# A change to a kernel

A Trainium2 kernel in raw Bass. Each change is traced through the code before it is run; then its result is given, and at the end why.

## The inputs

From the reference program:

~~~python
D_MODEL = 1024
BATCH = 1
SEQ = 256
DEPTH = 2
N_MIXERS = 3
RET_HEADS = 4
RET_QK_DIM = D_MODEL // RET_HEADS
RET_V_DIM = 2 * D_MODEL // RET_HEADS
RET_CHUNK = 256
S5_WIDTH = D_MODEL
S5_GROUP = 16
S5_GROUPS = S5_WIDTH // S5_GROUP
S5_STATE = 64
S5_CHUNK = 1024
S5_DT_MIN = 1e-3
S5_DT_MAX = 1e-1
MOBA_HEADS = 8
MOBA_HEAD_DIM = D_MODEL // MOBA_HEADS
MOBA_BLOCK = 256
MOBA_TOPK = 3
MOBA_Q_CHUNK = 32
D_FF = 3584
N_EXPERTS = 8
TOP_K = 2
MOE_BLOCK = 256
NORM_EPS = 1e-6
NEG_INF = -1e30
kernel_name = 'hybrid_retention_s5_moba_moe_trunk'
~~~

The reference program's inputs, by name, type and shape:

~~~text
x: float32 [1, 256, 1024]
norm_mix: float32 [2, 1024]
norm_ffn: float32 [2, 1024]
norm_final: float32 [1024]
ret_w_in: float32 [1, 1024, 6144]
ret_gn: float32 [1, 2048]
ret_w_out: float32 [1, 2048, 1024]
s5_w_in: float32 [1, 1024, 1024]
s5_a_re: float32 [1, 64, 64]
s5_a_im: float32 [1, 64, 64]
s5_log_step: float32 [1, 64]
s5_b_re: float32 [1, 64, 64, 16]
s5_b_im: float32 [1, 64, 64, 16]
s5_c_re: float32 [1, 64, 16, 64]
s5_c_im: float32 [1, 64, 16, 64]
s5_d: float32 [1, 1024]
s5_w_out: float32 [1, 1024, 2048]
moba_w_in: float32 [0, 1024, 3072]
moba_w_out: float32 [0, 1024, 1024]
ffn_w_gate: float32 [1, 1024, 3584]
ffn_w_up: float32 [1, 1024, 3584]
ffn_w_down: float32 [1, 3584, 1024]
moe_router: float32 [1, 1024, 8]
moe_w_gate: float32 [1, 8, 1024, 3584]
moe_w_up: float32 [1, 8, 1024, 3584]
moe_w_down: float32 [1, 8, 3584, 1024]
~~~

## The kernel

This version passes the check below. Parts that the changes do not touch are left out, as marked.

~~~python
import math
from contextlib import ExitStack
import numpy as np
import concourse.bass as bass
from concourse import mybir
F32 = mybir.dt.float32
F32R = mybir.dt.float32r
I32 = mybir.dt.int32
ALU = mybir.AluOpType
ACT = mybir.ActivationFunctionType
AX_X = mybir.AxisListType.X
P = 128
D = 1024
SEQ = 256
TT = SEQ // P
KT = D // P
# ... lines 17 to 23 left out
KEPT = SEQ // STEP
QUARTERS = 4
QPAIRS = PAIRS // QUARTERS
# ... lines 27 to 31 left out
EXPERTS = 8
SLOTS = P
UNIT = 2048
RAW = 6
SPLIT = 3
# ... lines 37 to 45 left out
MOE_U0 = S5_U0 + S5_IN_UNITS + S5_OUT_UNITS
# ... lines 47 to 115 left out
def trunk(nc, A, consts, out):
    with ExitStack() as ctx:
        def sem(name):
            return ctx.enter_context(nc.semaphore(name))
# ... lines 120 to 123 left out
        w_hi = place("weights_hi", [SPLIT, UNIT], F32R, 49152)
        w_lo = place("weights_lo", [SPLIT, UNIT], F32R, 73728)
        cst = place("constants", [C_LOADED], F32, 98304)
        SMALL = 98304 + 4 * C_LOADED
        H_OFF = SMALL + 5120
        resid = place("residual", [TT, D], F32, H_OFF)
        hn = place("normed_rows", [TT, D], F32, H_OFF + 8192)
        xt_hi = place("x_transposed_hi", [KT, SEQ], F32R, H_OFF + 16384)
        xt_lo = place("x_transposed_lo", [KT, SEQ], F32R, H_OFF + 24576)
        K_OFF = H_OFF + 32768
        cos_t = place("cos_table", [QUARTERS, QPAIRS * KEPT], F32, K_OFF)
        sin_t = place("sin_table", [QUARTERS, QPAIRS * KEPT], F32, K_OFF + 8192)
# ... lines 136 to 170 left out
        scan = place("scan", [2, QPAIRS * KEPT], F32, 8192)
        scan_tmp = place("scan_tmp", [QPAIRS * KEPT], F32, 12288)
        turned = place("turned", [QPAIRS * KEPT], F32, 14336)
# ... lines 174 to 181 left out
        hn_t = place("rows_transposed", [TT, KT, P], F32, K_OFF + 4096)
# ... lines 183 to 223 left out
        router = small("router", [KT, EXPERTS])
        logit = small("logits", [TT, EXPERTS])
# ... lines 226 to 231 left out
        r_exp = small("exp", [TT, EXPERTS])
        neg_top = small("neg_top", [TT])
# ... lines 234 to 248 left out
        PS = ctx.enter_context(nc.psum_tensor("PS", [P, 8, 512], F32))
# ... lines 250 to 261 left out
        def out_bank(tt, dh):
            return 4 + 2 * tt + dh
# ... lines 264 to 268 left out
        used = sem("units_used")
# ... lines 270 to 274 left out
        gains_t = sem("gains_transposed")
        gains_ready = sem("gains_ready")
        a_landed = sem("s5_a_landed")
        bc_landed = sem("s5_b_landed")
        cin_landed = sem("s5_c_landed")
# ... lines 280 to 290 stand in the diff
        rstd_done = sem("rstd_done")
        hn0_ready = sem("normed0_ready")
        hn1_ready = sem("normed1_ready")
        xt_done = sem("x_transposed")
        xhi_ready = sem("x_hi_ready")
# ... lines 296 to 339 left out
        scans_done = sem("scans_done")
        turned_ready = sem("turned_ready")
        im_part_ready = sem("states_im_part_ready")
        st_re_ready = sem("states_re_ready")
        st_im_ready = sem("states_im_ready")
        sy_done = sem("s5_y_done")
        sy_added = sem("s5_y_added")
        gelu_done = sem("gelu_done")
# ... lines 348 to 353 stand in the diff
        counted = sem("tokens_counted")
        half_gathered = sem("half_gathered")
        half_hi_ready = sem("half_gathered_hi_ready")
        half_lo_ready = sem("half_gathered_lo_ready")
        logits_done = sem("logits_done")
# ... lines 359 to 366 left out
        top_done = sem("top_done")
        exp_done = sem("exp_done")
# ... lines 369 to 394 left out
        last_halves = [(t, dh) for dh in range(2) for t in range(TT)]
        def half_of(rows, t, dh):
            return rows[:, t, dh * 512:dh * 512 + 512]
# ... lines 398 to 436 left out
        def _(sp):
# ... lines 438 to 443 left out
            def load(n, kt, src, e=None):
                if is_spare(n, e):
                    signal = spare_landed[n - SPARE_U0]
                    if n == SPARE_U0:
                        sp.wait_ge(resid_ready, 3)
                        sp.wait_ge(used, MOE_U0)
                else:
                    signal = landed[ring_number(n, e) % RAW]
                    if n >= RAW:
                        last = n - RAW
                        if is_first(e):
                            r = ring_number(n, e) - RAW
                            if is_lent(r):
                                if n == S5_OUT_U0 + RAW - LENT:
                                    sp.wait_ge(bt_done, 2 * QUARTERS)
                                    sp.wait_ge(direct_done, QUARTERS)
                                else:
                                    sp.wait_ge(sy_done, QUARTERS)
# ... lines 462 to 509 left out
            for ready, t in ((out0_ready, 0), (out1_ready, 1)):
                sp.wait_ge(ready, 1)
# ... lines 512 to 514 left out
        def _(pool):
            n_self = [0]
            def link(ins):
                n_self[0] += 1
                ins.then_inc(pool_self, 1)
                pool.wait_ge(pool_self, n_self[0])
            def tt(o, a, b, op):
                link(nc.gpsimd.tensor_tensor(o, a, b, op))
# ... lines 523 to 542 left out
            nc.gpsimd.tensor_tensor(p4[q, :], p4[q, :], p5[q, :], ALU.add).then_inc(den_done, 1)
# ... lines 544 to 546 left out
            mag, cos, sin, f_re, f_im = (par_in[q, i, :] for i in range(5))
# ... lines 548 to 564 left out
            mag, cos, sin, f_re, f_im = (par[:, i, :] for i in range(5))
# ... lines 566 to 602 left out
            x_re, x_im = b_re[:, :, :], b_im[:, :, :]
            wr, wi = f_re, f_im
            for i in range(STEP):
# ... lines 606 to 608 left out
                for dst, x, y, op in ((b_pow[i][0], x_re, x_im, ALU.subtract), (b_pow[i][1], x_im, x_re, ALU.add)):
# ... lines 610 to 612 left out
                    if i == STEP - 1 and op == ALU.add:
                        ins.then_inc(setup_done, 1)
                    else:
                        link(ins)
                x_re, x_im = b_pow[i]
                wr, wi = ab_re[:, :], ab_im[:, :]
            pool.dma_start(router[:, :, :], A["moe_router"][0].rearrange("(k p) e -> p k e", p=P)).then_inc(moe_landed, 16)
# ... lines 620 to 622 left out
            nc.gpsimd.tensor_tensor(router[:, :, :], router[:, :, :],
# ... lines 624 to 626 left out
            pool.wait_ge(used, FFN_U0 + 1)
# ... lines 628 to 633 left out
            for i in range(1, STEP):
                x_re, x_im = (c_pow[:, i - 1, j, :, :] for j in range(2))
                for j, (x, y, op) in enumerate(((x_re, x_im, ALU.add), (x_im, x_re, ALU.subtract))):
# ... lines 637 to 641 left out
                    else:
                        link(ins)
            def pad_b(q):
# ... lines 645 to 647 left out
                m = slice(QPAIRS * q, QPAIRS * (q + 1))
                for g, col in enumerate((C_LOW, C_HIGH)):
                    c = slice(GROUP_W * g, GROUP_W * (g + 1))
# ... lines 651 to 656 left out
            pool.wait_ge(lo_ready, S5_U0 - 1)
            pad_b(0)
            pool.wait_ge(used, S5_U0)
            for i in range(2):
                nc.gpsimd.memset(ct[i][:, :, :, :, :], 0.0).then_inc(ct_zero, 1)
# ... lines 662 to 676 stand in the diff
                tt(four[:, :, :], rows[:, :, 0:4], rows[:, :, 4:8], ALU.add)
                tt(two[:, :, :], four[:, :, 0:2], four[:, :, 2:4], ALU.add)
                tt(o.unsqueeze(2), two[:, :, 0:1], two[:, :, 1:2], ALU.add)
            def both_choices(o, values):
# ... lines 681 to 689 left out
            tt(r_cum[:, :, :], key[:, :, :], first_row, ALU.add)
            ts(row_of[0][:, :, :], r_second[:, :, :], float(ROWS - SLOTS), None, ALU.mult, ALU.bypass)
            tt(r_cum[:, :, :], r_cum[:, :, :], row_of[0][:, :, :], ALU.add)
# ... lines 693 to 705 left out
            link(nc.gpsimd.memset(row_of[0][:, :, LAST:EXPERTS], 0.0))
# ... lines 707 to 731 left out
        def _(act):
            n_self = [0]
            def link(ins):
                n_self[0] += 1
                ins.then_inc(act_self, 1)
                act.wait_ge(act_self, n_self[0])
            def copy(o, i):
                return nc.scalar.activation(o, i, ACT.Copy)
# ... lines 740 to 742 left out
            def split_hi(n, e=None):
# ... lines 744 to 748 left out
                if n >= SPLIT:
                    act.wait_ge(used, count(n - SPLIT + 1, e, FFN_UNITS))
                copy(w_hi[:, n % SPLIT, :], raw_unit(n, e)).then_inc(hi_ready, 1)
            def norm_rows():
# ... lines 753 to 760 left out
                nc.scalar.activation(std[:, :], ssq[:, :], ACT.Sqrt, scale=1.0 / D, bias=eps).then_inc(std_done, 1)
                act.wait_ge(rstd_done, 1)
                nc.scalar.activation(hn[:, 1, :], resid[:, 1, :], ACT.Copy, scale=rstd[:, 1:2]).then_inc(hn1_ready, 1)
            def norm_later(i):
# ... lines 765 to 768 left out
                act.wait_ge(resid_ready, i)
# ... lines 770 to 772 left out
                nc.scalar.activation(std[:, :], ssq[:, :], ACT.Sqrt, scale=1.0 / D, bias=eps).then_inc(std_done, 1)
# ... lines 774 to 783 left out
            def dense():
                for i in range(FFN_UNITS):
                    for s in range(STEPS):
# ... lines 787 to 798 left out
                        if i == f0 + 7:
                            act.wait_ge(mult_done, s + 1)
                            if s > 1:
                                act.wait_ge(used, FFN_U0 + ffn_first(s - 1) + 6)
                            copy(by_f_tile(ht_hi[s % 2]), act_cols).then_inc(act_hi, 1)
                    if i >= AHEAD:
                        split_hi(FFN_U0 + i)
            def ffn(u0, s0, tts, e=None, each=None):
                silu_at = {ffn_first(s) + 4: s for s in range(STEPS)}
                evac_at = {7 if s == 0 else 41 if s == STEPS - 1 else 6 * s + 6: s for s in range(STEPS)}
                for i in range(FFN_UNITS):
                    if i in silu_at:
                        s = s0 + silu_at[i]
                        act.wait_ge(used, count(u0 + ffn_first(silu_at[i]) + 2, e, FFN_UNITS))
# ... lines 813 to 827 left out
            copy(gains[:, :], PS[:, 7, 0:7 * KT]).then_inc(gains_ready, 1)
            act.wait_ge(landed[0], 16)
            copy(w_hi[:, 0, 0:UNIT // 2], raw[:, 0, 0:UNIT // 2]).then_inc(first_hi_half, 1)
            copy(w_hi[:, 0, UNIT // 2:UNIT], raw[:, 0, UNIT // 2:UNIT]).then_inc(hi_ready, 1)
# ... lines 832 to 835 left out
            nc.scalar.activation(dt[q, :], log_step[q, :], ACT.Exp).then_inc(dt_done, 1)
# ... lines 837 to 842 left out
            for h in range(HEADS):
                f0 = ret_first(h)
                last = RET_UNITS if h == HEADS - 1 else ret_first(h + 1)
                for n in range(f0, last):
                    if n == 3:
                        act.wait_ge(ar_done, 1)
                        nc.scalar.activation(par_in[q, 0, :], p1[q, :], ACT.Exp).then_inc(mag_done, 1)
# ... lines 850 to 852 left out
                    if h and n == f0 + 1:
                        act.wait_ge(bn_done, h)
                        nc.scalar.activation(hstd[:, :], bn_a[:, :, 1], ACT.Sqrt, bias=eps).then_inc(hstd_done, 1)
                    if h and n == f0 + 3:
                        evac_yt(h - 1)
                    if n == f0 + 4:
                        act.wait_ge(used, f0 + 2)
                        copy(qk_t[:, :, :, :], PS[:, 0:2, :].rearrange("p a (b c) -> p a b c", b=2)).then_inc(qk_copied, 1)
                    if h and n == f0:
                        act.wait_ge(used, ret_first(h - 1) + 6)
# ... lines 863 to 865 left out
                    if h == 1 and n == f0 + 2:
                        act.wait_ge(par_t, 1)
                        copy(par[:, :, :], PS[:, 4, 0:5 * PAIRS].rearrange("p (a m) -> p a m", a=5)).then_inc(par_ready, 1)
                    if h == HEADS - 1 and n == f0 + 8:
                        act.wait_ge(used, f0 + 6)
                        act.wait_ge(y_normed, h)
                        nc.scalar.activation(gated[:, :, :], PS[:, 0:2, :], ACT.Silu).then_inc(g_silu, 1)
                    if h == HEADS - 1 and n == f0 + 9:
                        act.wait_ge(bn_done, HEADS)
                        nc.scalar.activation(hstd[:, :], bn_a[:, :, 1], ACT.Sqrt, bias=eps).then_inc(hstd_done, 1)
# ... lines 876 to 888 left out
            def copy_b(q, a):
# ... lines 890 to 895 left out
                copy(to, rows).then_inc(bt_copied, 1)
            def pad_c(q):
# ... lines 898 to 901 left out
                for g in range(2):
                    h = slice(STATES * g, STATES * (g + 1))
                    to = ct[q % 2][h, :, :, :, :].rearrange("p i j a (s g n) -> p (i j) (a s) g n", g=2, n=GROUP_W)
                    copy(to[:, :, :, g, :], c_pow[h, :, :, QPAIRS * q:QPAIRS * (q + 1), :].rearrange("p i j m n -> p (i j) m n")
                         ).then_inc(ct_ready, 1)
            def copy_direct(q):
                act.wait_ge(direct_done, q + 1)
                if q > 1:
                    act.wait_ge(sy_done, q - 1)
                rows = PS[:, 3, TERMS:TERMS + QKT * (STEP - 1) * 32].rearrange("p (k n) -> p k n", n=32)
                to = direct[q % 2][:, :, :, :].rearrange("p a i n -> p (a i) n")
                copy(to, rows).then_inc(direct_ready, 1)
            def magnitudes(q):
                c = slice(QPAIRS * q, QPAIRS * (q + 1))
                if q == 0:
                    act.wait_ge(lo_ready, S5_U0 + 2)
                if q > 1:
                    act.wait_ge(scans_done, q - 1)
                copy(mag_t[q % 2][:, :, 1:KEPT], mag4[:, c].unsqueeze(2).to_broadcast([P, QPAIRS, KEPT - 1])).then_inc(mag_ready, 1)
                copy(mag_t[q % 2][:, :, 0:1], cst[:, C_ZERO:C_ZERO + 1].unsqueeze(1).to_broadcast([P, QPAIRS, 1])).then_inc(mag_ready, 1)
            def gelu(q):
                act.wait_ge(sy_added, q + 1)
                k = slice(2 * q, 2 * q + 2)
                nc.scalar.activation(u_t[:, k, :], u_t[:, k, :], ACT.Gelu_apprx_tanh).then_inc(gelu_done, 1)
            def gelu_hi(q):
                act.wait_ge(gelu_done, q + 1)
                act.wait_ge(used, S5_OUT_U0)
                k = slice(2 * q, 2 * q + 2)
                copy(xt_hi[:, k, :], u_t[:, k, :]).then_inc(xhi_ready, 1)
            copy_b(0, 0)
# ... lines 932 to 939 stand in the diff
            copy_direct(1)
            copy_b(1, 1)
            magnitudes(1)
            split_hi(S5_U0 + 4)
            copy_b(2, 0)
            pad_c(2)
            copy_direct(2)
# ... lines 947 to 952 left out
            copy_direct(3)
# ... lines 954 to 962 left out
            for n in range(7, S5_IN_UNITS + S5_OUT_UNITS):
                if n == 10:
                    act.wait_ge(used, S5_U0 + 7)
                    nc.scalar.activation(glu_gate[:, :, :], PS[:, 0:2, :], ACT.Sigmoid).then_inc(glu_sig, 1)
                split_hi(S5_U0 + n)
            split_hi(MOE_U0)
            act.wait_ge(used, S5_U0 + 11)
            act.wait_ge(glu_read, 1)
            nc.scalar.activation(glu_gate[:, :, :], PS[:, 4:6, :], ACT.Sigmoid).then_inc(glu_sig, 1)
            split_hi(MOE_U0 + 1)
            load_sqrt()
            act.wait_ge(resid0_ready, 1)
            nc.scalar.activation(hn[:, 0, :], resid[:, 0, :], ACT.Square, accum_out=ssq[:, 0:1]).then_inc(ssq0_done, 1)
            act.wait_ge(hnt_done, 1)
            copy(hn_t[:, 0, :, :], PS[:, 0:2, :].rearrange("p a (b c) -> p (a b) c", c=P)).then_inc(hnt_copied[0], 1)
            act.wait_ge(resid_ready, 3)
            nc.scalar.activation(hn[:, 1, :], resid[:, 1, :], ACT.Square, accum_out=ssq[:, 1:2]).then_inc(ssq1_done, 1)
# ... lines 980 to 985 stand in the diff
                    ins = nc.scalar.activation(xg_hi[:, kt, :], PS[:, 2 + half, kt % 4 * P:(kt % 4 + 1) * P], ACT.Copy,
                                               scale=gains[:, 3 * KT + kt:3 * KT + kt + 1])
                ins.then_inc(ready, 1)
            split_hi(MOE_U0 + 2)
            def gather_hi(g):
                act.wait_ge(gathered, g)
                copy(xg_hi[:, :, :], PS[:, 2:4, :].rearrange("p a (b c) -> p (a b) c", c=SLOTS)).then_inc(xg_hi_ready, 1)
            def y_out(p, e):
                act.wait_ge(used, count(MOE_U0 + (p * EXPERTS + 1) * FFN_UNITS, e, FFN_UNITS))
                if not (isinstance(e, int) and e == 0 and p == 0):
                    act.wait_ge(y_sent, count(16 + 16 * (EXPERTS - 1) * p, e, 16))
                copy(y_rows[:, 0:512], PS[:, 4, :]).then_inc(y0_copied, 1)
            def last_y_out():
                act.wait_ge(first_half_done, 1)
                act.wait_ge(y_sent, 16 + 16 * LAST)
                copy(y_rows[:, 0:512], PS[:, 4, :]).then_inc(y0_copied, 1)
            def experts(p):
                u0 = MOE_U0 + p * EXPERTS * FFN_UNITS
                if p:
                    gather_hi(EXPERTS * p + 1)
                    for i in range(AHEAD):
                        split_hi(u0 + i)
                def expert(e, first, last):
# ... lines 1009 to 1019 stand in the diff
                    ffn(u0, STEPS * (1 + EXPERTS * p), 1, e, each)
                    if not last:
                        gather_hi(count(EXPERTS * p + 2, e, 1))
                        for i in range(AHEAD):
                            split_hi(u0 + FFN_UNITS + i, e)
# ... lines 1025 to 1038 left out
            for i, (t, dh) in enumerate(last_halves):
                act.wait_ge(sum_ready, i + 1)
                nc.scalar.activation((slot_rows, back[0][0])[t][:, dh * 512:dh * 512 + 512], half_of(resid, t, dh), ACT.Square,
                                     accum_out=ssq_half[:, dh, t:t + 1]).then_inc(squares_done, 1)
            act.wait_ge(rest_ready, 1)
            act.wait_ge(squares_done, 4)
            for t in range(TT):
                ins = nc.scalar.activation(std[:, t:t + 1], ssq_half[:, 1, t:t + 1], ACT.Sqrt, scale=1.0 / D,
                                           bias=first_mean[:, t:t + 1])
# ... lines 1048 to 1052 left out
        def _(dve):
            n_self = [0]
            def link(ins):
                n_self[0] += 1
                ins.then_inc(dve_self, 1)
                dve.wait_ge(dve_self, n_self[0])
            def tt(o, a, b, op):
                return nc.vector.tensor_tensor(o, a, b, op)
            def split_lo(n, e=None):
                dve.wait_ge(hi_ready, count(n + 1, e, FFN_UNITS))
                tt(w_lo[:, n % SPLIT, :], raw_unit(n, e), w_hi[:, n % SPLIT, :].bitcast(F32),
# ... lines 1064 to 1072 left out
            def norm_later(i, n):
                dve.wait_ge(part_done, 2 * i - 1)
                tt(resid[:, 0, :], resid[:, 0, :], PS[:, 4:6, :].rearrange("p a b -> p (a b)"), ALU.add).then_inc(sum0_ready, 1)
                dve.wait_ge(part_done, 2 * i)
                tt(resid[:, 1, 0:512], resid[:, 1, 0:512], PS[:, 6, :], ALU.add)
                dve.wait_ge(used, n)
                tt(resid[:, 1, 512:D], resid[:, 1, 512:D], PS[:, 7, :], ALU.add).then_inc(resid_ready, 1)
# ... lines 1080 to 1102 left out
            def dense():
                for i in range(FFN_UNITS):
                    for s in range(STEPS):
                        f0 = ffn_first(s)
                        if i == f0 + 4:
                            dve.wait_ge(used, FFN_U0 + f0 + 2)
# ... lines 1109 to 1114 left out
                        if i == f0 + 6:
                            dve.wait_ge(silu_done, s + 1)
                            dve.wait_ge(used, FFN_U0 + f0 + 4)
# ... lines 1118 to 1131 left out
            def ffn(u0, s0, tts, e=None, each=None):
                mult_at = {ffn_first(s) + 6: s for s in range(STEPS)}
                evac_at = {7 if s == 0 else 41 if s == STEPS - 1 else 6 * s + 6: s for s in range(STEPS)}
                for i in range(FFN_UNITS):
                    if i in mult_at:
                        s = s0 + mult_at[i]
                        dve.wait_ge(silu_done, count(s + 1, e, STEPS))
                        dve.wait_ge(used, count(u0 + ffn_first(mult_at[i]) + 4, e, FFN_UNITS))
# ... lines 1140 to 1192 left out
            for h in range(HEADS):
                f0 = ret_first(h)
                last = RET_UNITS if h == HEADS - 1 else ret_first(h + 1)
                for n in range(f0, last):
# ... lines 1197 to 1205 left out
                    if n == f0 + 6 and h:
                        dve.wait_ge(used, f0 + 4)
# ... lines 1208 to 1214 left out
                if h == 0:
                    dve.wait_ge(used, f0 + 4)
# ... lines 1217 to 1228 left out
            def add_y(q):
                dve.wait_ge(sy_done, q + 1)
                for a in range(QKT):
                    k = QKT * q + a
                    ins = nc.vector.scalar_tensor_tensor(out=u_t[:, k, :], in0=u_t[:, k, :], scalar=d_skip[:, k:k + 1],
                                                         in1=PS[:, 5, a * SEQ:(a + 1) * SEQ], op0=ALU.mult, op1=ALU.add)
                ins.then_inc(sy_added, 1)
            def gelu_lo(q):
                k = slice(2 * q, 2 * q + 2)
                dve.wait_ge(xhi_ready, 3 * (KT // 2) + q + 1)
                tt(xt_lo[:, k, :], u_t[:, k, :], xt_hi[:, k, :].bitcast(F32), ALU.subtract).then_inc(xlo_ready, 1)
            def by_strip(t):
                return t.rearrange("p (a i s) -> p a i s", a=QKT, i=4)
            def states_of(q, within=None):
                cos, sin = cos_t[:, q, :], sin_t[:, q, :]
                re, im, tmp = scan[:, 0, :], scan[:, 1, :], scan_tmp[:, :]
# ... lines 1245 to 1247 left out
                tt(by_strip(re), bu_re, by_strip(cos), ALU.mult)
                link(tt(by_strip(im), bu_im, by_strip(sin), ALU.mult))
                link(tt(re, re, im, ALU.add))
                tt(by_strip(im), bu_im, by_strip(cos), ALU.mult)
                tt(by_strip(tmp), bu_re, by_strip(sin), ALU.mult).then_inc(bu_read, 1)
                dve.wait_ge(bu_read, q + 1)
                link(tt(im, im, tmp, ALU.subtract))
                dve.wait_ge(mag_ready, 2 * q + 2)
                for j in range(2):
                    ins = nc.vector.tensor_tensor_scan(scan[:, j, :], mag_t[q % 2][:, :, :].rearrange("p m s -> p (m s)"),
                                                       scan[:, j, :], 0.0, ALU.mult, ALU.add)
                ins.then_inc(scans_done, 1)
                dve.wait_ge(scans_done, q + 1)
                if q >= 2:
                    dve.wait_ge(sy_done, q - 1)
                x_re, x_im = (states[q % 2][:, j, :] for j in range(2))
                tt(x_re, re, cos, ALU.mult)
                if within:
# ... lines 1266 to 1276 stand in the diff
                tt(u_t[:, 2 * c:2 * c + 2, :], u, row, ALU.mult).then_inc(u_copied, 1)
            scale_u(0)
            split_lo(S5_U0 + 2)
            states_of(0, lambda: scale_u(1))
# ... lines 1281 to 1297 left out
            for n in range(7, S5_IN_UNITS + S5_OUT_UNITS):
                if n == 11:
                    dve.wait_ge(glu_sig, 1)
                    dve.wait_ge(used, S5_U0 + 8)
                    link(tt(glu_out[:, :, :], glu_gate[:, :, :], PS[:, 2:4, :], ALU.mult))
                    tt(resid[:, :, 0:512], resid[:, :, 0:512], glu_out[:, :, :], ALU.add).then_inc(glu_read, 1)
                split_lo(S5_U0 + n)
            for i in range(2):
# ... lines 1306 to 1317 stand in the diff
            dve.wait_ge(c2_landed, 16)
            dve.wait_ge(logits_done, 1)
            for t in range(TT):
                link(nc.vector.tensor_scalar(logit[:, t, :], PS[:, 6, t * EXPERTS:(t + 1) * EXPERTS], rstd[:, t:t + 1], None,
                                             ALU.mult))
            for t in range(TT):
                ins = nc.vector.max(top[:, t, :], logit[:, t, :])
            link(ins)
            def by_expert(t):
                return t.to_broadcast([P, TT, EXPERTS])
            tt(r_gt[:, :, :], logit[:, :, :], by_expert(top[:, :, 1:2]), ALU.is_gt)
            link(tt(r_eq[:, :, :], logit[:, :, :], by_expert(top[:, :, 1:2]), ALU.is_equal))
            nc.vector.tensor_tensor_scan(r_cum[:, :, :].rearrange("p t e -> p (t e)"), cst[:, C_RESET:C_LOADED],
                                         r_eq[:, :, :].rearrange("p t e -> p (t e)"), 0.0, ALU.mult, ALU.add)
            link(nc.vector.tensor_reduce(r_n[:, :], r_gt[:, :, :], AX_X, ALU.add))
            link(nc.vector.tensor_scalar(r_n[:, :], r_n[:, :], -1.0, 2.0, ALU.mult, ALU.add))
            link(tt(r_cum[:, :, :], r_cum[:, :, :], by_expert(r_n[:, :].unsqueeze(2)), ALU.is_le))
            link(tt(r_eq[:, :, :], r_eq[:, :, :], r_cum[:, :, :], ALU.mult))
            tt(chosen[:, :, :], r_gt[:, :, :], r_eq[:, :, :], ALU.add).then_inc(chosen_done, 1)
            dve.wait_ge(chosen_done, 1)
            nc.vector.tensor_scalar(neg_top[:, :], top[:, :, 0], -1.0, None, ALU.mult).then_inc(top_done, 1)
            nc.vector.tensor_tensor_scan(chosen_count[:, :, :].rearrange("p t e -> p (t e)"), cst[:, C_RESET:C_LOADED],
                                         chosen[:, :, :].rearrange("p t e -> p (t e)"), 0.0, ALU.mult,
                                         ALU.add).then_inc(chosen_counted, 1)
            dve.wait_ge(rank_done, 1)
            link(nc.vector.scalar_tensor_tensor(out=key[:, :, :], in0=PS[:, 6, 32:32 + TT * EXPERTS].rearrange("p (t e) -> p t e", t=TT),
                                                scalar=1.0, in1=chosen[:, :, :], op0=ALU.add, op1=ALU.mult))
# ... lines 1345 to 1351 left out
            for t, (row_ready, there, ready) in enumerate(first_lo):
# ... lines 1353 to 1360 left out
                ins.then_inc(ready, 1)
            split_lo(MOE_U0 + 2)
            def gate_weights():
                dve.wait_ge(exp_done, TT)
                link(tt(r_exp[:, :, :], r_exp[:, :, :], chosen[:, :, :], ALU.mult))
                link(nc.vector.tensor_reduce(r_n[:, :], r_exp[:, :, :], AX_X, ALU.add))
                link(nc.vector.reciprocal(r_n[:, :], r_n[:, :]))
                tt(gate_w[:, :, :], r_exp[:, :, :], by_expert(r_n[:, :].unsqueeze(2)), ALU.mult).then_inc(gates_ready, 1)
# ... lines 1369 to 1379 left out
            def add_scattered(i):
                t, dh = last_halves[i]
# ... lines 1382 to 1388 left out
            def y_out(p, e):
                dve.wait_ge(used, count(MOE_U0 + (p * EXPERTS + 1) * FFN_UNITS, e, FFN_UNITS))
# ... lines 1391 to 1393 left out
            def last_y_out():
                dve.wait_ge(used, MOE_U0 + EXPERTS * FFN_UNITS)
# ... lines 1396 to 1449 left out
            nc.vector.tensor_scalar(first_mean[:, :], ssq_half[:, 0, :], 1.0 / D, EPS, ALU.mult, ALU.add).then_inc(rest_ready, 1)
# ... lines 1451 to 1458 left out
        def _(pe):
            def mm(o, l, r, start, stop):
                return nc.tensor.matmul(o, l, r, start=start, stop=stop)
            def split_ready(n, e=None):
                pe.wait_ge(lo_ready, count(n + 1, e, FFN_UNITS))
            def product3(o, l_hi, l_lo, r_hi, r_lo, start, stop):
                mm(o, l_hi, r_hi, start, False)
                mm(o, l_hi, r_lo, False, False)
                return mm(o, l_lo, r_hi, False, stop)
            def rows_unit(n, half, banks, x_hi, x_lo, e=None, norm_i=None):
                split_ready(n, e)
                hi = w_hi[:, n % SPLIT, :].rearrange("p (k n) -> p k n", k=4)
                lo = w_lo[:, n % SPLIT, :].rearrange("p (k n) -> p k n", k=4)
                for k in range(4):
                    kt = 4 * half + k
                    x_ready(norm_i, kt)
                    for t, bank in enumerate(banks):
                        cols = slice(t * P, (t + 1) * P)
                        ins = product3(PS[:, bank, :], x_hi[:, kt, cols], x_lo[:, kt, cols], hi[:, k, :], lo[:, k, :],
                                       kt == 0, kt == KT - 1)
                ins.then_inc(used, 1)
            def cols_unit(n, bank, norm_i=None, between=None):
                split_ready(n)
                hi = w_hi[:, n % SPLIT, :].rearrange("p (k n) -> p k n", k=KT)
                lo = w_lo[:, n % SPLIT, :].rearrange("p (k n) -> p k n", k=KT)
# ... lines 1484 to 1494 left out
                ins.then_inc(used, 1)
            def last_unit(n, a_hi, a_lo):
                split_ready(n, LAST)
                hi = w_hi[:, n % SPLIT, :].rearrange("p (k n) -> p k n", k=2)
                lo = w_lo[:, n % SPLIT, :].rearrange("p (k n) -> p k n", k=2)
                for dh, done in enumerate((first_half_done, used)):
# ... lines 1501 to 1504 left out
                    ins.then_inc(done, 1)
            def closing_unit(n, a_hi, a_lo):
                split_ready(n)
                hi = w_hi[:, n % SPLIT, :].rearrange("p (k n) -> p k n", k=2)
                lo = w_lo[:, n % SPLIT, :].rearrange("p (k n) -> p k n", k=2)
                for t, dh, done in ((0, 0, None), (0, 1, part_done), (1, 0, part_done), (1, 1, used)):
# ... lines 1511 to 1514 left out
                    if done:
                        ins.then_inc(done, 1)
            def out_unit(n, half, tts, a_hi, a_lo, first, last, e=None):
                split_ready(n, e)
                hi = w_hi[:, n % SPLIT, :].rearrange("p (k n) -> p k n", k=2)
                lo = w_lo[:, n % SPLIT, :].rearrange("p (k n) -> p k n", k=2)
# ... lines 1521 to 1527 left out
                ins.then_inc(used, 1)
# ... lines 1529 to 1537 left out
            def plain(i):
                for t, (ready, n) in enumerate(((sum0_ready, i), (resid_ready, i))):
                    pe.wait_ge(ready, n)
# ... lines 1541 to 1559 left out
            def f_cols_unit(n, half, first_bank, norm_i=None):
                split_ready(n)
                hi = w_hi[:, n % SPLIT, :].rearrange("p (k n) -> p k n", k=4)
                lo = w_lo[:, n % SPLIT, :].rearrange("p (k n) -> p k n", k=4)
# ... lines 1564 to 1572 left out
                ins.then_inc(used, 1)
# ... lines 1574 to 1645 left out
            def idle_work(n, bank):
                for _ in range(n):
                    mm(PS[:, bank, 0:P], ident, ident, True, True)
# ... lines 1649 to 1668 left out
            for h in range(HEADS):
# ... lines 1670 to 1694 left out
                mm(PS[:, 2, :], scores[:, SEQ:SEQ + P], v_rows[:, 1, :], False, True).then_inc(y_done, 1)
# ... lines 1696 to 1704 left out
            idle_work(10, 0)
            pe.wait_ge(yt_hi, HEADS)
            idle_work(3, 0)
# ... lines 1708 to 1710 left out
            idle_work(16, 4)
# ... lines 1712 to 1723 left out
            def strip(i):
                return slice(32 * i, 32 * i + 32)
            def direct_terms(q):
# ... lines 1727 to 1729 left out
                for a in range(QKT):
                    for i in range(STEP - 1):
                        for j in range(2):
                            for s in range(4):
                                c = TERMS + (a * (STEP - 1) + i) * 32
                                o = PS[strip(s), 3, c:c + 32]
                                ins = mm(o, b_pad[:, 0, j, 4 * a + s, :], ct[q % 2][:, i, j, a, strip(s)], j == 0, j == 1)
                ins.then_inc(direct_done, 1)
            def s5_in(q):
                pe.wait_ge(u_copied, q + 1)
                pe.wait_ge(direct_ready, q + 1)
                for a in range(QKT):
                    pe.wait_ge(bt_copied, 2 * q + a + 1)
                    k = QKT * q + a
                    for j in range(2):
                        for i in range(STEP):
                            for s in range(4):
                                c = (j * QKT + a) * KEPT
                                o = PS[:, s, c + (1 if i else 0):c + KEPT]
                                u = u_t[strip(s), k, STEP - i:SEQ - i:STEP] if i else u_t[strip(s), k, 0:SEQ:STEP]
                                ins = mm(o, bt[strip(s), a, j, i, :], u, i == 0, i == STEP - 1)
                ins.then_inc(bu_done, 1)
            def s5_out(q):
# ... lines 1753 to 1759 stand in the diff
                    for i in range(STEP - 1):
                        for s in range(4):
                            mm(y[strip(s), a, i + 1:STEP, :], direct[q % 2][strip(s), a, i, :], u[strip(s), a, 1:STEP - i, :],
                               a == 0 and i == 0, False)
                    for l in range(STEP):
                        for j in range(2):
                            for s in range(4):
                                c = (4 * a + s) * KEPT
# ... lines 1768 to 1773 stand in the diff
            cols_unit(S5_U0, 0, 2, between=lambda: rstd_to_columns(2, 1))
            for q in range(QUARTERS):
                if q:
                    cols_unit(S5_U0 + q, U_BANK[q], between=lambda: turn_b(q, 0, 6))
# ... lines 1778 to 1783 left out
                    s5_out(q - 1)
            n = S5_OUT_U0
            pe.wait_ge(bu_read, QUARTERS)
            out_part(n, 0, 0)
            s5_out(QUARTERS - 1)
# ... lines 1789 to 1813 stand in the diff
            mm(PS[:, 6, 32:32 + EXPERTS], tri, chosen[:, 0, :], True, True)
            mm(PS[:, 6, 40:40 + EXPERTS], ones, chosen[:, 0, :], True, False)
            mm(PS[:, 6, 40:40 + EXPERTS], tri, chosen[:, 1, :], False, True).then_inc(rank_done, 1)
            idle_work(4, 4)
            def turned(kt):
                return PS[:, 2 + kt // 4, kt % 4 * P:(kt % 4 + 1) * P]
            def gather_first():
                pe.wait_ge(pick_ready, 1)
                for half, there in enumerate((half_gathered, gathered)):
                    for kt in range(4 * half, 4 * half + 4):
                        for t in range(TT):
                            ins = mm(turned(kt), resid[:, t, kt * P:(kt + 1) * P], pick[:, t, :], t == 0, t == TT - 1)
                    ins.then_inc(there, 1)
                mm(PS[:, 6, 64:64 + EXPERTS], ones, chosen[:, 0, :], True, False)
                mm(PS[:, 6, 64:64 + EXPERTS], ones, chosen[:, 1, :], False, True).then_inc(counted, 1)
            def turn_slots(p, e):
                pe.wait_ge(slots_landed, count(16 * EXPERTS * p, e, 16))
                for kt in range(KT):
                    ins = nc.tensor.transpose(turned(kt), slot_rows[:, kt * P:(kt + 1) * P], ident)
                ins.then_inc(gathered, 1)
            def scatter():
                pe.wait_ge(put_ready, 1)
                pe.wait_ge(y0_copied, EXPERTS)
                for t, dh in last_halves:
                    if dh and t == 0:
                        pe.wait_ge(y1_copied, EXPERTS)
                    mm(PS[:, 2 + 4 * t + dh, :], put_g[:, t, :], y_rows[:, dh * 512:dh * 512 + 512],
                       True, True).then_inc(scattered, 1)
            def experts(p):
                u0 = MOE_U0 + p * EXPERTS * FFN_UNITS
# ... lines 1844 to 1899 left out
~~~

## The check

Each version is built for the chip and then run in the instruction-level simulator with its race detector on. The run must end, and the outputs must be finite and agree with the reference within bounds. A version can fail by a data race, a semaphore race, a deadlock, NaN or inf, wrong values, a read of memory that it has not written, or a refusal by the build. The simulator fills memory that was never written with NaN and refuses most reads of bytes that still belong to an earlier tile. The race detector takes semaphore waits and drains, with what follows from them, as order. Queue order serves between TensorE's matmuls and transposes, except in the row-tile case below; on another engine it does not order a compute instruction's write after an earlier compute instruction's read, whatever the distance. It also counts as data races, when nothing orders them, two engines on one PSUM bank and 32-partition quadrant, reads included; two matmuls from different row tiles of one tiling mode into one bank and quadrant; and two Pool instructions in which different Q7 cores both read or both write the same 16 partitions, the cores being counted from each operand's start partition. A wait on an engine's compute instruction covers its earlier compute instructions. Most reads of SBUF or PSUM bytes last written under another tensor's name are refused, padding included.

## Change 1, to the kernel above

~~~diff
--- before.py
+++ after.py
@@ -280,11 +280,13 @@
         moe_landed = sem("moe_params_landed")
         fin_landed = sem("final_gain_landed")
         resid_ready = sem("residual_ready")
+        last_im_ready = sem("last_states_im_ready")
         part_done = sem("last_products_part_done")
         sum0_ready = sem("residual0_of_norm_ready")
         gate_scaled = sem("gate_scaled")
         diag_ready = sem("rstd_diagonal_ready")
         row_done = sem("rstd_row_done")
+        glu0_done = sem("glu_last_unit_tile0_done")
         ssq0_done = sem("ssq0_done")
         ssq1_done = sem("ssq1_done")
         std_done = sem("std_done")
@@ -348,6 +350,7 @@
         glu_sig = sem("glu_sigmoid_done")
         glu_read = sem("glu_gate_read")
         resid0_ready = sem("residual0_ready")
+        hnt1_copied = sem("hn_t_tile1_second_half_copied")
         hnt_done = sem("rows_transposed_done")
         hnt_copied = [sem(f"rows_transposed_copied{t}") for t in range(TT)]
         router_ready = sem("router_scaled")
@@ -662,15 +665,15 @@
             for qt in range(QUARTERS):
                 if qt + 1 < QUARTERS:
                     pad_b(qt + 1)
-                pool.wait_ge(scans_done, qt + 1)
-                nc.gpsimd.tensor_tensor(turned[:, :], scan[:, 0, :], sin_t[:, qt, :], ALU.mult).then_inc(turned_ready, 1)
                 if qt < QUARTERS - 1:
+                    pool.wait_ge(scans_done, qt + 1)
+                    nc.gpsimd.tensor_tensor(turned[:, :], scan[:, 0, :], sin_t[:, qt, :], ALU.mult).then_inc(turned_ready, 1)
                     pool.wait_ge(turned_ready, qt + 1)
                     pool.wait_ge(im_part_ready, qt + 1)
                     x_im = states[qt % 2][:, 1, :]
                     nc.gpsimd.tensor_tensor(x_im, x_im, turned[:, :], ALU.add).then_inc(st_im_ready, 1)
                     pool.wait_ge(st_im_ready, qt + 1)
-            pool.wait_ge(st_im_ready, QUARTERS)
+            pool.wait_ge(last_im_ready, 1)
             pool.dma_start(gain_row[:, :], A["norm_ffn"][1:2, :].to_broadcast([P, D])).then_inc(moe_landed, 16)
             first_row = cst[:, C_FIRST_ROW:C_RESET].rearrange("p (t e) -> p t e", t=TT)
             def over_experts(o, rows):
@@ -932,8 +935,8 @@
             copy_b(0, 1)
             pad_c(0)
             magnitudes(0)
+            copy_direct(0)
             split_hi(S5_U0 + 2)
-            copy_direct(0)
             split_hi(S5_U0 + 3)
             copy_b(1, 0)
             pad_c(1)
@@ -980,6 +983,11 @@
             act.wait_ge(ssq0_done, 4)
             act.wait_ge(ssq1_done, 4)
             nc.scalar.activation(std[:, :], ssq[:, :], ACT.Sqrt, scale=1.0 / D, bias=eps).then_inc(std_done, 1)
+            act.wait_ge(hnt_done, 2)
+            copy(hn_t[:, 1, 0:KT // 2, :], PS[:, 2, :].rearrange("p (b c) -> p b c", c=P)).then_inc(hnt_copied[1], 1)
+            act.wait_ge(top_done, 1)
+            for t in range(TT):
+                nc.scalar.activation(r_exp[:, t, :], logit[:, t, :], ACT.Exp, bias=neg_top[:, t:t + 1]).then_inc(exp_done, 1)
             for half, (there, ready) in enumerate(((half_gathered, half_hi_ready), (gathered, xg_hi_ready))):
                 act.wait_ge(there, 1)
                 for kt in range(4 * half, 4 * half + 4):
@@ -1009,11 +1017,6 @@
                     def each(i):
                         if i == 2 and not first:
                             y_out(p, e - 1)
-                        if i == 8 and first and p == 0:
-                            act.wait_ge(top_done, 1)
-                            for t in range(TT):
-                                nc.scalar.activation(r_exp[:, t, :], logit[:, t, :], ACT.Exp,
-                                                     bias=neg_top[:, t:t + 1]).then_inc(exp_done, 1)
                         if i == 19 and last and p == 0:
                             act.wait_ge(put_t_done, 1)
                             copy(put_g[:, :, :], PS[:, 6, 0:2 * P].rearrange("p (a b) -> p a b", a=2)).then_inc(put_ready, 1)
@@ -1266,11 +1269,15 @@
                     within()
                 link(tt(tmp, im, sin, ALU.mult))
                 tt(x_re, x_re, tmp, ALU.subtract).then_inc(st_re_ready, 1)
+                if q == QUARTERS - 1:
+                    dve.wait_ge(st_re_ready, q + 1)
+                    tt(x_im, im, cos, ALU.mult)
+                    link(tt(tmp, re, sin, ALU.mult))
+                    tt(x_im, x_im, tmp, ALU.add).then_inc(last_im_ready, 1)
+                    return
                 tt(x_im, im, cos, ALU.mult).then_inc(im_part_ready, 1)
                 dve.wait_ge(turned_ready, q + 1)
                 dve.wait_ge(im_part_ready, q + 1)
-                if q == QUARTERS - 1:
-                    tt(x_im, x_im, turned[:, :], ALU.add).then_inc(st_im_ready, 1)
             def scale_u(c):
                 dve.wait_ge(used, S5_U0 + c + 1)
                 u, row = by_token(PS[:, U_BANK[c], :], 2)
@@ -1306,12 +1313,12 @@
                 split_lo(MOE_U0 + i)
             dve.wait_ge(glu_read, 1)
             dve.wait_ge(glu_sig, 2)
-            dve.wait_ge(used, MOE_U0)
-            for t, ready in enumerate((resid0_ready, resid_ready)):
+            for t, (done, n, ready) in enumerate(((glu0_done, 1, resid0_ready), (used, MOE_U0, resid_ready))):
+                dve.wait_ge(done, n)
                 link(tt(glu_out[:, t, :], glu_gate[:, t, :], PS[:, 6 + t, :], ALU.mult))
                 tt(resid[:, t, 512:D], resid[:, t, 512:D], glu_out[:, t, :], ALU.add).then_inc(ready, 1)
             dve.wait_ge(hnt_done, 2)
-            nc.vector.tensor_copy(hn_t[:, 1, :, :], PS[:, 2:4, :].rearrange("p a (b c) -> p (a b) c", c=P)).then_inc(hnt_copied[1], 1)
+            nc.vector.tensor_copy(hn_t[:, 1, KT // 2:KT, :], PS[:, 3, :].rearrange("p (b c) -> p b c", c=P)).then_inc(hnt1_copied, 1)
             dve.wait_ge(std_done, 4)
             nc.vector.reciprocal(rstd[:, :], std[:, :]).then_inc(rstd_done, 1)
             dve.wait_ge(rstd_done, 4)
@@ -1753,7 +1760,10 @@
                 if q:
                     pe.wait_ge(sy_added, q)
                 pe.wait_ge(st_re_ready, q + 1)
-                pe.wait_ge(st_im_ready, q + 1)
+                if q == QUARTERS - 1:
+                    pe.wait_ge(last_im_ready, 1)
+                else:
+                    pe.wait_ge(st_im_ready, q + 1)
                 y = PS[:, 5, :].rearrange("p (a c l) -> p a l c", a=QKT, l=STEP)
                 u = u_t[:, QKT * q:QKT * (q + 1), :].rearrange("p a (c l) -> p a l c", l=STEP)
                 for a in range(QKT):
@@ -1768,6 +1778,16 @@
                                 ins = mm(y[strip(s), a, l, :], ct[q % 2][:, l, j, a, strip(s)], states[q % 2][:, j, c:c + KEPT],
                                          False, a == QKT - 1 and l == STEP - 1 and j == 1)
                 ins.then_inc(sy_done, 1)
+            def last_part(n):
+                split_ready(n)
+                hi = w_hi[:, n % SPLIT, :].rearrange("p (k n) -> p k n", k=4)
+                lo = w_lo[:, n % SPLIT, :].rearrange("p (k n) -> p k n", k=4)
+                for t, done in enumerate((glu0_done, used)):
+                    cols = slice(t * P, (t + 1) * P)
+                    for k in range(4):
+                        ins = product3(PS[:, 6 + t, :], xt_hi[:, 4 + k, cols], xt_lo[:, 4 + k, cols], hi[:, k, :], lo[:, k, :],
+                                       False, k == 3)
+                    ins.then_inc(done, 1)
             def out_part(n, half, bank):
                 pe.wait_ge(xlo_ready, 3 * (KT // 2) + 2 * half + 2)
                 rows_unit(n, half, (bank, bank + 1), xt_hi, xt_lo)
@@ -1789,25 +1809,32 @@
             for dh in range(2):
                 for half in range(2):
                     for part in range(2):
-                        if dh + half + part:
+                        if dh + half + part == 3:
+                            last_part(n)
+                        elif dh + half + part:
                             out_part(n, half, 4 * dh + 2 * part)
                         n += 1
             pe.wait_ge(glu_read, 1)
             pe.wait_ge(glu_sig, 2)
-            idle_work(5, 4)
             for t, (sum_ready, n) in enumerate(((resid0_ready, 1), (resid_ready, 3))):
                 pe.wait_ge(sum_ready, n)
                 for kt in range(KT):
                     ins = nc.tensor.transpose(PS[:, 2 * t + kt // 4, kt % 4 * P:(kt % 4 + 1) * P],
                                               resid[:, t, kt * P:(kt + 1) * P], ident)
                 ins.then_inc(hnt_done, 1)
-                idle_work((2, 3)[t], 4)
+                idle_work((4, 0)[t], 4)
             pe.wait_ge(router_ready, 1)
             for t in range(TT):
                 pe.wait_ge(hnt_copied[t], 1)
+                if t:
+                    pe.wait_ge(hnt1_copied, 1)
                 for kt in range(KT):
-                    ins = mm(PS[:, 6, t * EXPERTS:(t + 1) * EXPERTS], hn_t[:, t, kt, :], router[:, kt, :],
-                             kt == 0, kt == KT - 1)
+                    for i in range(4):
+                        tokens = slice(32 * i, 32 * i + 32)
+                        ins = mm(PS[tokens, 6, t * EXPERTS:(t + 1) * EXPERTS], hn_t[:, t, kt, tokens], router[:, kt, :],
+                                 kt == 0, kt == KT - 1)
+                if t == 0:
+                    idle_work(5, 4)
             ins.then_inc(logits_done, 1)
             idle_work(9, 4)
             pe.wait_ge(chosen_done, 1)
~~~

### Trace

1. The diff, in its order:
   - Semaphores `last_im_ready`, `glu0_done` and `hnt1_copied` are added.
   - Pool's `turned` product for quarter 3 is removed, and Pool's wait before the `gain_row` DMA becomes `last_im_ready` 1.
   - ACT's `copy_direct(0)` moves ahead of `split_hi(S5_U0 + 2)`.
   - ACT copies bank 2 into `hn_t[:, 1, 0:4]`, and the two router Exps move out of `each(8)`.
   - DVE's quarter 3 computes the whole imaginary part.
   - The GLU tail waits `glu0_done` for tile 0 and `used` for tile 1. DVE copies only bank 3 into `hn_t[:, 1, 4:8]`.
   - PE's `s5_out(3)` waits `last_im_ready`, and `last_part` replaces the last `out_part`.
   - Idle products change, and the logits are made in four 32-token strips in bank 6.

2. Quarter 3 on DVE. Is `scan_tmp` overwritten while still read? `x_re = x_re - tmp` increments `st_re_ready`, and DVE waits for 4 before `tt(tmp, re, sin, ALU.mult)`. The trips q = 0..3 each increment it once, so 4 is exactly this instruction. `x_im = im*cos` has no link of its own, but the following linked product waits, and that wait covers it. The final add then sees both operands. The sign matches the old form: im·cos + re·sin. The `re` and `im` slices are unchanged after the scan, and `scans_done` 4 was awaited.

3. May `states[1][:, 1, :]` be overwritten at q = 3? The last writer was Pool at qt = 1, followed by PE's `s5_out(1)`, which waited `st_im_ready` 2. DVE waits `sy_done` q-1 = 2, so both are behind it.

4. Counts after the removal. `turned_ready`, `im_part_ready` and `st_im_ready` now end at 3. Pool's trips qt = 0, 1, 2 wait 1, 2, 3 on each. DVE returns before waiting `turned_ready` 4. PE waits `st_im_ready` 1, 2, 3 and then `last_im_ready` 1. Pool's old wait for 4 is replaced. No printed wait asks for 4 on any of the three. The omitted ranges are not visible, so the verdict rests on the printed ones.

5. Does Pool's later work still come after all use of the scan buffers? `last_im_ready` is on DVE's last instruction of quarter 3, after its reads of `cos_t`, `sin_t`, `scan` and `scan_tmp`. Pool's own last read of `scan` is at qt = 2, and Pool awaited it. DVE also waited `turned_ready` 3 before quarter 3 rewrote `scan`. The DMA is as well ordered as before.

6. `copy_direct(0)` moved. Can its wait `direct_done` 1 need the unit that now comes later on ACT? PE runs `cols_unit(S5_U0 + q)` only under `if q`, inside the loop over quarters, so unit 2 belongs to q = 2. The direct terms for quarter 0 need `b_pad` and `ct[0]`. `pad_b(0)` waits `lo_ready` S5_U0-1, and the zeroing of `ct` waits `used` S5_U0. ACT's `pad_c(0)` and `copy_b(0, ·)` still precede the copy. DVE does `scale_u(0)` before its `split_lo(S5_U0 + 2)`, so `u_copied` 1 does not need the moved split either. PE's `s5_in(0)` needs `direct_ready` 1, which now arrives sooner. The call of `direct_terms(0)` itself is in omitted lines. The next `direct_terms` must come after `s5_in(0)` has used bank 3, whose order against ACT's read is the unchanged `direct_ready` wait.

7. `split_hi(S5_U0 + 2)` waited `used` S5_U0. Does `copy_direct(0)` lose that order? `direct_done` is incremented after PE ran past `cols_unit(S5_U0)`, which is later than that count. Nothing is lost.

8. `last_part`, reached when dh = half = part = 1. The old call was `out_part(n, 1, 6)`: banks 6 and 7, kt = 4..7, start false, stop at kt 7. The new one writes `PS[:, 6 + t]` with `xt_hi[:, 4 + k]`, start False and stop at k == 3: the same operands and the same sum per bank. The dropped `xlo_ready` wait for half 1 was already made by the unit just before, on the same queue. `split_ready(n)` is kept. `glu0_done` becomes 1 after tile 0 and `used` becomes MOE_U0 after tile 1, so ring counts stand.

9. DVE now works on tile 0 while PE fills tile 1. DVE reads bank 6 and PE writes bank 7. The Trainium skill's PSUM page makes the collision a matter of bank and quadrant, so these are apart. PE's next write to bank 6 is the logits, after `resid_ready` 3, which covers both DVE reads.

10. Might `glu_out[:, 0, :]` share bytes with something `last_part` still reads? At n == 11 DVE writes all of `glu_out` after only `used` S5_U0+8, with the later output units still reading `xt_hi`, `xt_lo` and weights. The passing kernel had that overlap without a race, so the buffer is apart from those operands. ACT's early Square writes `hn[:, 0, :]` at H_OFF + 8192, below `xt_hi` at H_OFF + 16384. `glu_gate[:, 1]` was already read after `resid0_ready` before the change.

11. Transposes and idle work. PE waits `glu_read` 1 and `glu_sig` 2 before touching banks 0 to 3 or bank 4. Tile 0 goes to banks 0 and 1, tile 1 to 2 and 3. `idle_work(0, 4)` is an empty loop. The idle work between the logits groups writes bank 4, which ACT has finished reading by `glu_sig` 2. `ins` belongs to the outer scope, so `logits_done` still sits on the last logits product.

12. Copies of tile 1. ACT waits `hnt_done` 2 and reads bank 2. DVE waits the same and reads bank 3, so there is no shared bank. Shapes are [P, 4, 128] on both sides. PE at t = 1 waits both `hnt_copied[1]` and `hnt1_copied` before reading kt 0..7. `gather_first` rewrites banks 2 and 3 later on PE, so both reads are covered. `hn_t[:, 1]` lies at K_OFF + 8192 onward, over `sin_t`. Its last readers are DVE in quarter 3, before `resid_ready`, and Pool at qt = 2, awaited through `turned_ready`.

13. Logits strips. For each kt, i = 0..3 uses stationary columns 32i..32i+31 and writes partitions 32i..32i+31. This is K = 128, so there is one row tile and four column tiles, with no clash of row tiles. The skill's PSUM page says a starting product clears the bank's bits in the quadrants it writes. Each quadrant has its own start at kt = 0 and then seven adds. At t = 1 the start clears the bits of the finished t = 0 columns but not their data. Strips at 0/32/64/96 satisfy the tile position rule. The values equal the 128-wide form.

14. Exps moved. Can ACT block at `top_done` 1 on something behind it? `top_done` needs `logits_done`, `rstd_done` 4, `c2_landed` and `chosen_done`. `logits_done` needs `hnt_copied[0]`, `hnt_copied[1]`, `hnt1_copied` and `router_ready`. ACT issues its two copies and the Sqrt before the wait. DVE's path to `neg_top` has no wait on ACT's gathered copies. `half_gathered` is awaited later by ACT only. No cycle appears in printed lines.

15. Exp data. `neg_top` carries `top_done`, and `logit` was written earlier on DVE, so both are covered. `exp_done` still reaches TT once, since the old block was gated on first and p == 0. `gate_weights` still waits for it before modifying `r_exp`. Exp after Sqrt needs another table, which the skill's ScalarE page says the compiler back end loads.

16. Weighing. Every changed access that can be followed is ordered. The riskiest are DVE's tile 0 read during `last_part`, closed by `dve.wait_ge(done, n)` on `glu0_done` with separate banks, and the strip logits, closed by per-quadrant starts. What remains is an omitted wait on one of the semaphores that now stops at 3, or an omitted dependency of `direct_terms(0)`. Neither has support in printed lines. The forecast is a pass.

Verdict before the run: it passes the check (chance of passing: 87 in 100).

### Result

The version passed the check.

## Why change 1 passed

A near version failed with a semaphore race:

~~~text
SemaphoreRace: DVE (I-4294) increments semaphore 190:states_im_ready from 3 to 4 and is not ordered after Pool (I-1722)'s wait for it >= 3, which can be met by Pool (I-1720) (incremented it to 3) and also by this update: on hardware the wait may pass after either.
~~~

From that version to this one:

~~~diff
--- before.py
+++ after.py
@@ -281,4 +281,5 @@
         fin_landed = sem("final_gain_landed")
         resid_ready = sem("residual_ready")
+        last_im_ready = sem("last_states_im_ready")
         part_done = sem("last_products_part_done")
         sum0_ready = sem("residual0_of_norm_ready")
@@ -673,5 +674,5 @@
                     nc.gpsimd.tensor_tensor(x_im, x_im, turned[:, :], ALU.add).then_inc(st_im_ready, 1)
                     pool.wait_ge(st_im_ready, qt + 1)
-            pool.wait_ge(st_im_ready, QUARTERS)
+            pool.wait_ge(last_im_ready, 1)
             pool.dma_start(gain_row[:, :], A["norm_ffn"][1:2, :].to_broadcast([P, D])).then_inc(moe_landed, 16)
             first_row = cst[:, C_FIRST_ROW:C_RESET].rearrange("p (t e) -> p t e", t=TT)
@@ -1273,5 +1274,5 @@
                     tt(x_im, im, cos, ALU.mult)
                     link(tt(tmp, re, sin, ALU.mult))
-                    tt(x_im, x_im, tmp, ALU.add).then_inc(st_im_ready, 1)
+                    tt(x_im, x_im, tmp, ALU.add).then_inc(last_im_ready, 1)
                     return
                 tt(x_im, im, cos, ALU.mult).then_inc(im_part_ready, 1)
@@ -1760,5 +1761,8 @@
                     pe.wait_ge(sy_added, q)
                 pe.wait_ge(st_re_ready, q + 1)
-                pe.wait_ge(st_im_ready, q + 1)
+                if q == QUARTERS - 1:
+                    pe.wait_ge(last_im_ready, 1)
+                else:
+                    pe.wait_ge(st_im_ready, q + 1)
                 y = PS[:, 5, :].rearrange("p (a c l) -> p a l c", a=QKT, l=STEP)
                 u = u_t[:, QKT * q:QKT * (q + 1), :].rearrange("p a (c l) -> p a l c", l=STEP)
~~~

The easiest place to break was the handover of the last quarter's imaginary part from Pool to DVE. Before the change, DVE also made the fourth increment of `st_im_ready`. It came behind `dve.wait_ge(turned_ready, q + 1)`, and Pool made its fourth `turned` product only after its own `pool.wait_ge(st_im_ready, qt + 1)` for 3. That chain put DVE's increment after Pool's wait.

The change removes Pool's fourth product and DVE's wait for it. DVE in quarter 3 still waits `sy_done` 2 and reaches `turned_ready` 3 in quarter 2, but neither follows Pool's wait for `st_im_ready` 3 or Pool's increment to 3, which that wait counts. Pool increments `turned_ready` to 3 before both.

The near version kept DVE's increment on `st_im_ready`. Its message says so: DVE takes it from 3 to 4, unordered after Pool's wait for 3, which Pool's own increment or DVE's could meet.

The passing version ends DVE's sum with `.then_inc(last_im_ready, 1)`. In the printed code Pool alone increments `st_im_ready`, to 3, and waits on it after each increment. `last_im_ready` gets one increment, and its two printed waits, on Pool and on PE in `s5_out(3)`, both ask for 1. The rule that a wait must not be one that the increment it counts could meet and another, unordered increment could also meet comes from the message.

On a chip. No chip run of this version is shown, and a pass in the simulator leaves that open.

The trace in hindsight. The forecast was right. Step 4 comes nearest to the cause: it recounts three increments and waits of 1, 2, 3, with the last signal on `last_im_ready`, and those numbers hold. It tests only whether each wait is reachable, not which engines may meet it, so the reason for the separate semaphore is missed. Step 16 ranks the tile 0 read and the strip logits as riskiest and leaves the handover out. Step 10 closes `glu_out` on the earlier kernel's pass, not on its placement. Steps 4, 6, 14 and 16 lean on left-out lines. The result settles for the simulator the doubts about waits on the semaphores that stop at 3 and about `direct_terms(0)`.

To carry over. When a change drops a cross-engine wait that stood before an increment, check whether another engine's wait on that semaphore for a lower count can now be met by that increment; recounting the totals does not show this.
